# A change to a kernel

A Trainium2 kernel in Tile. Each change is traced through the code before it is run; then its result is given, and at the end why.

## The inputs

From the reference program:

~~~python
D_MODEL = 1024
BATCH = 1
SEQ = 2048
DEPTH = 1
CTX_LEN = 256
GRID_W = 64
RET_HEADS = 4
RET_DK = 128
RET_DV = 128
RET_CHUNK = 128
RET_W = RET_HEADS * RET_DV
RET_SCALE = RET_DK ** -0.5
ATT_HEADS = 8
ATT_KV_HEADS = 2
ATT_GROUP = ATT_HEADS // ATT_KV_HEADS
ATT_HD = 64
ATT_W = ATT_HEADS * ATT_HD
ATT_SCALE = ATT_HD ** -0.5
Q_BLOCK = 128
MIX_W = RET_W + ATT_W
D_FF = 4 * D_MODEL
ROPE_BASE = 10000.0
EPS = 1e-6
RQ_OFF = 0
RK_OFF = RQ_OFF + RET_HEADS * RET_DK
RV_OFF = RK_OFF + RET_HEADS * RET_DK
RG_OFF = RV_OFF + RET_W
AQ_OFF = RG_OFF + RET_W
AK_OFF = AQ_OFF + ATT_W
AV_OFF = AK_OFF + ATT_KV_HEADS * ATT_HD
D_IN = AV_OFF + ATT_KV_HEADS * ATT_HD
SPLIT_IDX = [RK_OFF, RV_OFF, RG_OFF, AQ_OFF, AK_OFF, AV_OFF]
kernel_name = "hybrid_retention_gqa_dit_layer"
_drawn_inputs = setup_inputs
def setup_inputs(seed: int = 0) -> dict:
    key = jax.random.key(seed)
    ks = jax.random.split(key, 17)
    f32 = jnp.float32
    nrm = lambda k, shape, s: jax.random.normal(k, shape, f32) * s
    base_rate = -(5.0 + jnp.arange(RET_HEADS, dtype=f32)) * np.float32(np.log(2.0))
    return {
        "x": nrm(ks[0], (BATCH, SEQ, D_MODEL), 1.0),
        "c": nrm(ks[1], (BATCH, D_MODEL), 1.0),
        "ctx": nrm(ks[2], (BATCH, CTX_LEN, D_MODEL), 1.0),
        "c_ctx": nrm(ks[3], (D_MODEL,), 1.0),
        "w_mod": nrm(ks[4], (DEPTH, D_MODEL, 6 * D_MODEL), 0.01),
        "b_mod": nrm(ks[5], (DEPTH, 6 * D_MODEL), 0.02),
        "norm1_g": 1.0 + nrm(ks[6], (DEPTH, D_MODEL), 0.02),
        "norm2_g": 1.0 + nrm(ks[7], (DEPTH, D_MODEL), 0.02),
        "w_in": nrm(ks[8], (DEPTH, D_MODEL, D_IN), D_MODEL ** -0.5),
        "w_out": nrm(ks[9], (DEPTH, MIX_W, D_MODEL), MIX_W ** -0.5),
        "ret_log_rate": base_rate[None, None, :] + nrm(ks[10], (DEPTH, 2, RET_HEADS), 0.05),
        "ret_gn_g": 1.0 + nrm(ks[11], (DEPTH, RET_W), 0.02),
        "q_norm_g": 1.0 + nrm(ks[12], (DEPTH, ATT_HD), 0.02),
        "k_norm_g": 1.0 + nrm(ks[13], (DEPTH, ATT_HD), 0.02),
        "w_ff1": nrm(ks[14], (DEPTH, D_MODEL, D_FF), D_MODEL ** -0.5),
        "w_ff2": nrm(ks[15], (DEPTH, D_FF, D_MODEL), D_FF ** -0.5),
        "final_norm_g": 1.0 + nrm(ks[16], (D_MODEL,), 0.02),
    }
def setup_inputs(seed=0):
    import zlib
    import numpy as np
    out = dict(_drawn_inputs(seed))
    spreads = {}
    factors = {'ctx': 4.538,
     'c_ctx': 7.475,
     'norm1_g': 8.0,
     'norm2_g': 8.0,
     'ret_gn_g': 8.0,
     'q_norm_g': 8.0,
     'k_norm_g': 8.0,
     'final_norm_g': 2.86}
    for name, (base, spread) in spreads.items():
        noise = np.random.default_rng([zlib.crc32(name.encode()), seed]).standard_normal(out[name].shape)
        drawn = base * np.exp(spread * noise) if base else spread * noise
        out[name] = jnp.asarray(drawn.astype(out[name].dtype))
    for name, factor in factors.items():
        out[name] = (out[name] * factor).astype(out[name].dtype)
    return out
~~~

## The kernel

This version passes the check below. Parts that the changes do not touch are left out, as marked.

~~~python
import math
from contextlib import ExitStack
import numpy as np
import concourse.bass as bass
import concourse.tile as tile
from concourse import mybir
from concourse._compat import with_exitstack
from concourse.masks import make_identity
F32 = mybir.dt.float32
F32R = mybir.dt.float32r
F16 = mybir.dt.float16
BF16 = mybir.dt.bfloat16
# ... lines 13 to 15 left out
AX = mybir.AxisListType
PSUM = bass.MemoryType.PSUM
DRAM = bass.MemoryType.DRAM
P = 128
D = 1024
KT = D // P
SEQ = 2048
CTX = 256
NT = SEQ // P
# ... lines 25 to 28 left out
HD = 64
DFF = 4096
EPS = 1e-6
# ... lines 32 to 36 left out
C_RQ, C_RK, C_RV, C_RG, C_AQ, C_AKV = 0, 512, 1024, 1536, 2048, 2560
# ... lines 38 to 42 left out
def layer_kernel(ctx: ExitStack, tc: tile.TileContext, a: dict, out: bass.AP):
    nc = tc.nc
    mm = nc.tensor.matmul
    const = ctx.enter_context(tc.tile_pool(name="const", bufs=1, reuse_waits="tile"))
# ... lines 47 to 49 left out
    def split(hi, lo, src, eng=None):
        nc.scalar.activation(hi, src, AF.Copy)
        (eng or nc.vector).tensor_tensor(lo, src, f32(hi), op=ALU.subtract)
    def split16(hi, lo, src, eng=None):
        nc.scalar.activation(hi, src, AF.Copy)
        (eng or nc.vector).tensor_tensor(lo, src, hi, op=ALU.subtract)
    half = const.tile([P, 8], F32, name="half")
    nc.gpsimd.memset(half, -0.5)
    def rsqrt(pool, src, n, scale, tag):
        v, y = (pool.tile([P, 8], F32, name=f"r{x}_{tag}", tag=f"r{x}")[:, :n] for x in "vy")
        nc.gpsimd.tensor_scalar(v, src, scale, EPS, op0=ALU.mult, op1=ALU.add)
        nc.gpsimd.tensor_tensor(y, v, half[:, :n], op=ALU.pow)
        return y
    def scratch(name, n, shape, dtype=F32):
        return [dram.tile(shape, dtype, name=f"{name}{i}", tag=f"{name}{i}") for i in range(n)]
    rk_d = scratch("rk", NK, [P, 512])
    rv_d = scratch("rv", NK, [P, 512])
    rg_d = scratch("rg", NT, [P, 512])
    aq_d = scratch("aq", NT, [P, 2, 4, P], F16)
    qt_d = scratch("qt", NT, [P, 512])
    kt_d = scratch("kt", NT, [P, 512])
    av_d = dram.tile([P, 2, NK, HD], F32, name="av", tag="av")
    sf_d = scratch("sf", NT, [P, 512])
    vm_d = dram.tile([P], F32, name="vm", tag="vm")
    sm_d = dram.tile([P, 6], F32, name="smd", tag="smd")
# ... lines 75 to 81 stand in the diff
    s1 = const.tile([P, 2, KT], F32, name="s1")
    a2 = const.tile([P, KT], F32, name="a2")
    s2 = const.tile([P, KT], F32, name="s2")
# ... lines 85 to 91 stand in the diff
        nc.vector.tensor_scalar_max(x, x, 1e-15)
        nc.vector.tensor_single_scalar(x.bitcast(I32), x.bitcast(I32), 0x7F800000, op=ALU.bitwise_and)
    keep = ctx.enter_context(ExitStack())
    kp = keep.enter_context(tc.tile_pool(name="kp", bufs=1, reuse_waits="tile"))
    ks = kp.tile([P, 2, NK * P], F16, name="ks")
    wv = kp.tile([P, 2, NK, VW + 1], F16, name="wv")
# ... lines 98 to 101 left out
    class Group:
        def __init__(self, n, t, g):
            self.n, self.t, self.g = n, t, g
            self.p, self.hi, self.lo, self.s, self.m = {}, {}, {}, {}, {}
        def load(self, pool=None, tag="qr", bufs=4):
            self.qr = (pool or qp).tile([P, 2, 4, P], F16, name="qr", tag=tag, bufs=bufs)
# ... lines 108 to 124 left out
        def maximum(self, i):
            h, r = i // 9, i % 9
            m = self.m.pop(i)
            if r < 8:
                src, dst = m, self.nm[:, h, r // 4, r % 4 : r % 4 + 1]
            else:
                src, dst = m.rearrange("p (e k) -> p e k", e=2), self.nm[:, h, :, 4]
# ... lines 132 to 137 left out
        def turn(self):
# ... lines 139 to 143 left out
        def rows2(self):
            lo = self.qr[96:, 1]
# ... lines 146 to 156 left out
        def cast(self, j):
            hi = self.hi[j] = pp.tile([P, 2, 512], F16, name="phi", tag="phi")
            nc.scalar.activation(hi, self.p[j], AF.Copy)
        def low(self, j, i=None):
            if i in (None, 0):
                self.lo[j] = pp.tile([P, 2, 512], F16, name="plo", tag="plo")
            lo, p, hi = self.lo[j], self.p[j], self.hi[j]
# ... lines 164 to 167 left out
        def values(self, j):
# ... lines 169 to 172 left out
            hi, lo = self.hi.pop(j), self.lo.pop(j)
# ... lines 174 to 188 left out
        def combine(self, ats):
            if self.g == 0:
                ats[self.t] = room_tile("ma")
            at = ats[self.t][:, 4 * HD * self.g : 4 * HD * (self.g + 1)]
# ... lines 193 to 197 left out
    with ExitStack() as st:
        xp = st.enter_context(tc.tile_pool(name="xp", bufs=4, reuse_waits="tile"))
        tp = st.enter_context(tc.tile_pool(name="tp", bufs=2, reuse_waits="tile"))
        hp = st.enter_context(tc.tile_pool(name="hp", bufs=6, reuse_waits="tile"))
        wp = st.enter_context(tc.tile_pool(name="wp", bufs=6, reuse_waits="tile"))
        sg = st.enter_context(tc.tile_pool(name="sg", bufs=3, reuse_waits="tile"))
        op = st.enter_context(tc.tile_pool(name="op", bufs=2, reuse_waits="tile"))
        sm = st.enter_context(tc.tile_pool(name="sm", bufs=3, reuse_waits="tile"))
        one = st.enter_context(tc.tile_pool(name="one", bufs=1, reuse_waits="tile"))
        psM = st.enter_context(tc.tile_pool(name="psM", bufs=1, space=PSUM, reuse_waits="tile"))
        psT = st.enter_context(tc.tile_pool(name="psT", bufs=2, space=PSUM, reuse_waits="tile"))
        psO = st.enter_context(tc.tile_pool(name="psO", bufs=5, space=PSUM, reuse_waits="tile"))
# ... lines 210 to 226 left out
            def __init__(self, q, b):
                self.q, self.w = q, {}
                self.b = b[:, q % 2 * self.W : (q % 2 + 1) * self.W]
# ... lines 230 to 267 left out
            def add(i, k):
                w = x.pop((i, k))
                if k == 0:
                    x["acc"] = one.tile([P, 512], F32, name="macc", tag="mb")
                for r in range(2):
                    c, acc = cc[:, k + r, :1], x["acc"]
                    if k + r == 0:
                        nc.vector.tensor_scalar_mul(acc, w[:, r], c)
                    else:
                        nc.vector.scalar_tensor_tensor(acc, w[:, r], c, acc, op0=ALU.mult, op1=ALU.add)
                if (i, k) != (1, KT - 2):
                    load(*((i, k + 2) if k + 2 < KT else (1, 0)))
# ... lines 280 to 282 left out
                    x["ps"] = psM.tile([P, 512], F32, name="mps", tag="mps")
# ... lines 284 to 314 left out
            ss = sm.tile([P, k], F32, name="ss", tag=f"ss{k}", bufs=2)
# ... lines 316 to 319 left out
                junk = tp.tile([P, D], BF16, name="junk", tag="junk", bufs=1)
# ... lines 321 to 356 left out
            hi = wp.tile([P, 2, 512], F32R, name="whi", tag="whi")
            lo = wp.tile([P, 2, 512], F32R, name="wlo", tag="wlo")
# ... lines 359 to 362 left out
        g2 = one.tile([P, 2, 2, HD], F32, name="g2")
# ... lines 364 to 380 left out
            t1 = op.tile([P, 512], F32, name="t1", tag="t1")
            t2 = op.tile([P, 512], F32, name="t2", tag="t2")
# ... lines 383 to 409 left out
        later = []
        def post(col, kind, i, ps):
# ... lines 412 to 419 left out
                y = op.tile([P, 512], F32, name="ys", tag="ys")
# ... lines 421 to 446 left out
                y = op.tile([P, 512], F32, name="ys", tag="ys")
# ... lines 448 to 457 left out
                y = op.tile([P, 512], F32, name="ys", tag="ys")
# ... lines 459 to 472 left out
            else:
# ... lines 474 to 489 left out
                def turn(kn=kn):
# ... lines 491 to 495 left out
        def value_parts():
# ... lines 497 to 513 left out
            def scale():
# ... lines 515 to 539 left out
        def ff_scales():
            x = {}
            def spread():
                w = xp.tile([P, D], F32, name="fs", tag="x", bufs=6)
# ... lines 544 to 558 left out
            def scales():
                b = x["b"] = sm.tile([P, 16], F32, name="fsb", tag="fsb", bufs=1)
                nc.vector.tensor_reduce(
                    b[:, 10:16], x["m"].rearrange("p (q a) -> p a q", a=6), axis=AX.X, op=ALU.max
                )
                nc.vector.tensor_copy(b[:, :4], b[:, 10:14])
                w1, w2, ma, ms, h, c = (b[:, i : i + 1] for i in range(6))
                nc.vector.scalar_tensor_tensor(h, ma, 32.0, ms, op0=ALU.mult, op1=ALU.add)
                nc.vector.tensor_scalar_mul(h, h, 1.001)
                nc.vector.tensor_tensor(c, ma, ms, op=ALU.add)
                nc.vector.scalar_tensor_tensor(c, w1, 1025.0, c, op0=ALU.mult, op1=ALU.mult)
                for v in (w1, w2, h, c):
                    binade(v)
                nc.vector.reciprocal(b[:, 6:7], h)
                nc.vector.tensor_scalar_mul(b[:, 6:7], b[:, 6:7], 4096.0)
                for v in (a2, s2):
                    nc.vector.tensor_scalar_mul(v, v, b[:, 6:7])
                nc.vector.reciprocal(sc1, w1)
                nc.vector.tensor_scalar_mul(sc1, sc1, 4096.0)
                nc.vector.reciprocal(b[:, 7:8], c)
# ... lines 579 to 593 stand in the diff
                nc.vector.tensor_reduce(m, g, axis=AX.X, op=ALU.max, apply_absolute_value=True)
                for v in (w, y, m):
                    binade(v)
                nc.vector.tensor_scalar_mul(y, y, 2.0**-10)
                nc.vector.tensor_tensor(gns[:, 0:1], y, y, op=ALU.mult)
# ... lines 599 to 602 left out
                nc.vector.reciprocal(t, sco)
                for i, v in enumerate((y, inv)):
                    h = xp.tile([P, D], F32, name="fh", tag="x", bufs=6)
                    nc.vector.tensor_scalar(h, g, t, v, op0=ALU.mult, op1=ALU.mult)
                    nc.sync.dma_start(g1_d[i].unsqueeze(0), h[:1])
            return [spread, scales, output_scales]
        def decay_tables():
            x = {}
            def load():
                x["rel"] = xp.tile([P, 4, P], F32, name="rel", tag="x", bufs=6)
                nc.sync.dma_start(x["rel"], a["rel"])
                w = x["w"] = xp.tile([P, D], F32, name="dw", tag="x", bufs=6)
                nc.sync.dma_start(w[:, :8], a["ret_log_rate"][0].rearrange("a b -> (a b)").partition_broadcast(P))
                nc.sync.dma_start(w[:, 8:10], a["pos"])
            def rates():
                w = x["w"]
                lr, u, w1, ln, z, zz, lg, big = (w[:, 8 * i : 8 * i + 8] for i in (0, 2, 3, 4, 5, 6, 7, 8))
# ... lines 620 to 648 left out
            def rest():
# ... lines 650 to 667 left out
        def products(ps, h, w, width, ks):
            hi, lo = h
            for k in ks:
                wh, wl = (x[:, k % 2, :width] for x in w[k // 2])
# ... lines 672 to 674 left out
        def start():
# ... lines 676 to 678 left out
            pairs = [load_x(G[i : i + 2]) for i in range(0, len(G), 2)]
            hs, w, begun, raw = new_h(G), [], {}, []
# ... lines 681 to 720 left out
        hs, w, begun = start()
# ... lines 722 to 779 left out
        for fn in later:
            fn()
    attn = ctx.enter_context(ExitStack())
    side = ctx.enter_context(ExitStack())
    def pool(stack, name, bufs=1, **kw):
        return stack.enter_context(tc.tile_pool(name=name, bufs=bufs, reuse_waits="tile", **kw))
# ... lines 786 to 791 left out
    sm = pool(side, "sm2", 3, side="right")
    xp = pool(side, "wx", 2, side="right")
    banks = ctx.enter_context(ExitStack())
# ... lines 795 to 810 left out
    def bank(i, shape=(P, 4, P)):
        return psX.tile(list(shape), F32, name=f"bank{i}", tag=f"bank{i}")
    events = {}
    def on(k, phase, fn, *args):
        events.setdefault((k, phase), []).append((fn, args))
    def run(k, phase):
        for fn, args in events.pop((k, phase), ()):
# ... lines 818 to 823 left out
        while what not in settled:
            link()
    def rsqrt_chain(src, n, scale, tag, chain=chain, eps=EPS):
        v, y = (sm.tile([P, n], F32, name=f"c{x}_{tag}", tag=f"c{x}_{tag}") for x in "vy")
        chain.append(lambda: nc.gpsimd.tensor_scalar(v, src, scale, eps, op0=ALU.mult, op1=ALU.add))
        chain.append(lambda: nc.gpsimd.tensor_tensor(y, v, half[:, :n], op=ALU.pow))
        return y
# ... lines 831 to 868 left out
    def room_tile(tag, dtype=F32, shape=(P, 512)):
        return rp.tile(list(shape), dtype, name=tag, tag=tag, bufs=BUFS.get(tag, 1))
# ... lines 871 to 911 left out
            nc.vector.tensor_tensor(new("at", c), x.pop(("ps", c)), dT, op=ALU.mult)
# ... lines 913 to 944 left out
            nc.gpsimd.tensor_tensor(o, o, x["gate", c], op=ALU.mult)
# ... lines 946 to 988 left out
    rest = []
    def rest_steps(n):
        for _ in range(min(n, len(rest))):
            fn, *args = rest.pop(0)
            fn(*args)
# ... lines 994 to 998 left out
        def fetch(k, n):
            w = xp.tile([P, 2, 512], F32, name="wos", tag="xr", bufs=3)
            src = a["w_out"][0, k * P : (k + 2) * P, n * 512 : (n + 1) * 512]
            nc.sync.dma_start(w, src.rearrange("(k p) n -> p k n", p=P))
            w_[k, n], w_[k + 1, n] = w[:, 0], w[:, 1]
        def gate(k, n):
            g = w_["g", k // 4][:, n * 512 : (n + 1) * 512]
            nc.gpsimd.tensor_tensor(w_[k, n], w_[k, n], g, op=ALU.mult)
        def part(k, n, i):
            c = slice(n * 512, (n + 1) * 512)
            if i == 0:
                nc.scalar.activation(wo[:, k, 0, c], w_[k, n], AF.Copy)
            else:
                nc.vector.tensor_tensor(wo[:, k, 1, c], w_[k, n], wo[:, k, 0, c], op=ALU.subtract)
# ... lines 1013 to 1023 left out
    def output_tile(t, k, last):
# ... lines 1025 to 1032 left out
                nc.tensor.transpose(y["ps"][:, q], src[:, q * P : (q + 1) * P], ident)
        def part(w, i):
            y[w, i] = room_tile(w + "hl"[i], F16, (P, 4, P))
            if i == 0:
                nc.scalar.activation(y[w, 0], y["ps"], AF.Copy)
            else:
                nc.vector.tensor_tensor(y[w, 1], y["ps"], y[w, 0], op=ALU.subtract)
        def product(n, k):
# ... lines 1041 to 1043 left out
            hi, lo = y[w, 0][:, k % 4], y[w, 1][:, k % 4]
            wh, wl = (wo[:, k, i, n * 512 : (n + 1) * 512] for i in range(2))
# ... lines 1046 to 1048 left out
        def add(n):
            c = slice(n * 512, (n + 1) * 512)
            xc = y["x"][:, c]
            nc.vector.scalar_tensor_tensor(xc, y["acc", n], sco, xc, op0=ALU.mult, op1=ALU.add)
        def square(n):
            if n == 0:
                y["ss"] = sm.tile([P, 2], F32, name="ss", tag="ss")
            c = slice(n * 512, (n + 1) * 512)
            junk = xp.tile([P, 512], F32, name="junk", tag="u")
            nc.scalar.activation(junk, y["x"][:, c], AF.Square, accum_out=y["ss"][:, n : n + 1])
        def store_x():
            nc.sync.dma_start(x1_d[t], y["x"])
        def root():
            ss = y["ss"]
# ... lines 1063 to 1071 left out
                nc.tensor.transpose(y["ps"][:, i], y["x"][:, (4 * q + i) * P : (4 * q + i + 1) * P], ident)
# ... lines 1073 to 1075 left out
            nc.vector.tensor_tensor(u, y["ps"], bc(a2[:, s].unsqueeze(2), [P, 4, P]), op=ALU.mult)
# ... lines 1077 to 1092 left out
        for j, at in enumerate(places):
# ... lines 1094 to 1096 left out
        made = k + places[15] + 1
# ... lines 1098 to 1100 left out
        on(made + 1, "late", root)
        on(made + 4, "late", norm)
        if last:
            for q in range(2):
                rest.extend([(f, q) for f in (transpose_x, modulate, shift_, store_h)])
            return made, made + 5
        for q in range(2):
            at = k + (31 if t == 1 else 27) + q
            on(at, "pe", transpose_x, q)
            on(at + 1, "early", modulate, q)
            on(at + 1, "late", shift_, q)
            on(at + 2, "dma", store_h, q)
        return made, at + 3
    halves = [list(range(NT - 1, NT // 2 - 1, -1)), list(range(NT // 2 - 1, -1, -1))]
    def h_pair(hf, j):
        x = {}
        def fetch(g):
            w = xp.tile([P, KT, P], F32, name="hb", tag="hb", bufs=2)
            nc.sync.dma_start(w, h2_d[halves[hf][j + 4 * g]])
            x[f"b1{g + 1}"], x[f"b2{g + 1}"] = w[:, :4], w[:, 4:]
        def add(to, p, q, at=None):
# ... lines 1122 to 1141 stand in the diff
    done = attention()
    retention(24)
    output_weights(44)
    for n, t in enumerate(range(NT - 1, -1, -1)):
        made_at, last = output_tile(t, R0 + 43 + RF * n, n == NT - 1)
        if t in halves[0][4:]:
# ... lines 1148 to 1342 stand in the diff
                run(k, phase)
# ... lines 1344 to 1437 stand in the diff
    def freqs(n):
        return (np.float32(10000.0) ** (-np.arange(n, dtype=f) / f(n))).astype(f)
    ang = (t[:, None] * freqs(64)).astype(f)
    c, s = np.cos(ang).astype(f), np.sin(ang).astype(f)
    ret = np.stack([np.concatenate([c, c], 1), np.concatenate([-s, s], 1)], 1)
    row = np.repeat(np.arange(SEQ // 64, dtype=f), 64)
    col = np.tile(np.arange(64, dtype=f), SEQ // 64)
# ... lines 1445 to 1482 left out
~~~

## The check

Each version is built for the chip and then run in the instruction-level simulator with its race detector on. The run must end, and the outputs must be finite and agree with the reference within bounds. A version can fail by a data race, a semaphore race, a deadlock, NaN or inf, wrong values, a read of memory that it has not written, or a refusal by the build. The simulator fills memory that was never written with NaN and refuses most reads of bytes that still belong to an earlier tile. Tile gives a tile its slot at its first write; tiles of one tag take their slots in the order in which the code first writes them, while other ready work may be reordered; a deadlock over slots is found when the kernel is built.

## Change 1, to the kernel above

~~~diff
--- before.py
+++ after.py
@@ -75,7 +75,9 @@
     g1_d = [dram.tile([D], F32, name=f"g1d{i}", tag=f"g1d{i}") for i in range(2)]
     h2_d = scratch("h2", NT, [P, KT, P])
     x1_d = scratch("x1", NT, [P, D])
-    hf_d = [scratch(f"hf{i}", 7, [P, 2, 4, 512], F16) for i in range(2)]
+    hf_d = scratch("hf", 7, [P, 2, 4, 512], F16)
+    u_d = [scratch(f"u{i}", 2, [4, P, 4, 4, P]) for i in range(4)]
+    wf_d = [scratch(f"wf{i}", 7, [P, 4, 2, 512], F16) for i in range(4)]
     gs_d = dram.tile([D], F32, name="gs", tag="gs")
     gate_d = [dram.tile([D], F32, name=f"gate{r}", tag=f"gate{r}") for r in range(2)]
     a1 = const.tile([P, 2, KT], F32, name="a1")
@@ -85,7 +87,7 @@
     wmx = const.tile([P, 88], F32, name="wmx")
     sc1 = const.tile([P, 1], F32, name="sc1")
     scu = const.tile([P, 1], F32, name="scu")
-    sc2 = const.tile([P, 1], F32, name="sc2")
+    scw = const.tile([P, 1], F32, name="scw")
     gns = const.tile([P, 2], F32, name="gns")
     sco = const.tile([P, 1], F32, name="sco")
     def binade(x):
@@ -579,15 +581,13 @@
                 nc.vector.tensor_scalar_mul(b[:, 7:8], b[:, 7:8], 64.0)
                 nc.vector.tensor_tensor(scu, h, w1, op=ALU.mult)
                 nc.vector.scalar_tensor_tensor(scu, scu, 2.0**-24, b[:, 7:8], op0=ALU.mult, op1=ALU.mult)
-                g, m = x["g", 1], b[:, 8:9]
-                nc.vector.tensor_reduce(m, g, axis=AX.X, op=ALU.max, apply_absolute_value=True)
-                binade(m)
-                nc.vector.scalar_tensor_tensor(w2, m, 2.0, w2, op0=ALU.mult, op1=ALU.mult)
-                nc.vector.reciprocal(m, w2)
-                nc.vector.tensor_scalar(g, g, m, 8192.0, op0=ALU.mult, op1=ALU.mult)
+                nc.vector.reciprocal(scw, w2)
+                nc.vector.tensor_scalar_mul(scw, scw, 4096.0)
+                g, t = x["g", 1], b[:, 8:9]
+                nc.vector.tensor_tensor(t, c, c, op=ALU.mult)
+                nc.vector.tensor_scalar_mul(t, t, 2.0**-24)
+                nc.vector.tensor_scalar(g, g, t, w2, op0=ALU.mult, op1=ALU.mult)
                 nc.sync.dma_start(gs_d.unsqueeze(0), g[:1])
-                nc.vector.tensor_tensor(sc2, c, c, op=ALU.mult)
-                nc.vector.scalar_tensor_tensor(sc2, sc2, 2.0**-25, w2, op0=ALU.mult, op1=ALU.mult)
             def output_scales():
                 b, g = x["b"], x["g", 0]
                 w, y, m, t = (b[:, i : i + 1] for i in (14, 15, 8, 9))
@@ -1122,20 +1122,24 @@
             x[to] = x[at] if at else xp.tile([P, 4, P], F32, name="hs", tag="hu", bufs=3)
             nc.gpsimd.tensor_tensor(x[to], x[p], x[q], op=ALU.subtract)
         def form(i, w):
+            if hf == 1:
+                f = hs[1, i][:, :, :, j * P : (j + 1) * P]
+                split16(f[:, 0], f[:, 1], x[w], nc.gpsimd if i % 2 else nc.vector)
+                return
             f = xp.tile([P, 2, 4, P], F16, name="hp", tag="hp", bufs=2)
             split16(f[:, 0], f[:, 1], x[w], nc.gpsimd)
             x["made"] = i, f
         def store():
             if "made" in x:
                 i, f = x.pop("made")
-                nc.sync.dma_start(hf_d[hf][i][:, :, :, j * P : (j + 1) * P], f)
+                nc.sync.dma_start(hf_d[i][:, :, :, j * P : (j + 1) * P], f)
         steps = [(fetch, 0), (fetch, 1), (add, "t1", "b12", "b11"), (form, 0, "b11"), (add, "t2", "b22", "t1")]
         steps += [(form, 5, "t1"), (add, "t3", "b22", "b12", "b12"), (form, 1, "t2"), (add, "t4", "b21", "t2", "t1")]
         steps += [(form, 3, "b21"), (form, 2, "t3"), (form, 6, "b22"), (form, 4, "t4")]
         def step(fn, *at):
             store()
             fn(*at)
-        return [lambda at=at: step(*at) for at in steps] + [store]
+        return [lambda at=at: step(*at) for at in steps] + [store] * (hf == 0)
     for i in range(3):
         on(18 + i, "begin", more_keys, 0, i)
         on(26 + 4 * i, "late", more_keys, 1, i)
@@ -1148,195 +1152,355 @@
             for i, step in enumerate(h_pair(0, 11 - t)):
                 on(last + (2 + i if i < 2 else 4 + 2 * i), "dma" if i < 2 else "late", step)
     FB = 256
-    NF = FB // P
     NB = DFF // FB
-    NM = NT // 2
-    ff = {}
+    AHEAD = 6
+    ITEMS = [(b, (0,)) for b in range(AHEAD)] + [(b, (0, 1)) for b in range(AHEAD, NB)]
+    ITEMS += [(b, (1,)) for b in range(AHEAD)]
+    PLACE = {b % NB: ((b - AHEAD) // 4, (b - AHEAD) % 4) for b in range(AHEAD, AHEAD + NB)}
+    ff = {"job": 0}
     early_ff = ctx.enter_context(ExitStack())
     late_ff = ctx.enter_context(ExitStack())
+    class Ring:
+        def __init__(self, *slots):
+            self.slots, self.n = [], 0
+            for slot in slots:
+                self.extend(*slot)
+        def extend(self, pool, tag, n):
+            self.slots += [(pool, tag, n)] * n
+            self.n = 0
+        def tile(self, shape, dtype, name):
+            pool, tag, n = self.slots[self.n % len(self.slots)]
+            self.n += 1
+            return pool.tile(list(shape), dtype, name=name, tag=tag, bufs=n)
+    hs = {}
     def open_early():
         attn.close()
         keep.close()
-        ff["h"] = pool(early_ff, "fh", 7)
-        ff["w1"] = pool(early_ff, "fw", 7)
-        ff["r"] = pool(early_ff, "fr")
-        ff["ps1"] = pool(early_ff, "fp1", 4, space=PSUM)
+        ff["h"] = [pool(early_ff, "fh0", 7)]
+        ff["w"] = Ring((pool(early_ff, "fw"), "w", 7))
+        ff["r"] = Ring((pool(early_ff, "fr"), "r", 6))
+        ff["ps"] = Ring((pool(early_ff, "fp1", space=PSUM), "p", 4))
     def open_late():
         room.close()
-        ff["w2"] = pool(late_ff, "fw2", 4, side="right")
-        ff["s"] = pool(late_ff, "fs", 4, side="right")
-        ff["up"] = pool(late_ff, "fq", 6, side="right")
-        ff["a"] = pool(late_ff, "fa", 8, side="right")
-        ff["x"] = pool(late_ff, "fx", 1, side="right")
+        ff["h"].append(pool(late_ff, "fh1", 7, side="right"))
+        ff["w"].extend(pool(late_ff, "fw2", side="right"), "w", 3)
+        ff["r"].extend(pool(late_ff, "fr2", side="right"), "r", 5)
+        ff["ps"].extend(pool(late_ff, "fp2", space=PSUM), "p", 2)
         ff["sm"] = pool(late_ff, "fsm", 2, side="right")
-        ff["ps2"] = [pool(late_ff, "fp2", 2, space=PSUM)]
         one = pool(late_ff, "f1", 1, side="right")
         ff["g2"] = one.tile([P, D], F32, name="g2b")
         nc.sync.dma_start(ff["g2"], gs_d.partition_broadcast(P))
         ff["fg"] = one.tile([P, D], F32, name="fgb")
         nc.sync.dma_start(ff["fg"], a["final_norm_g"].partition_broadcast(P))
-    raw1, w1, w2, hs = {}, {}, {}, {}
-    def fetch_w1(b):
-        f0 = b % NB * FB
+        for i in range(7):
+            hs[1, i] = ff["h"][1].tile([P, 2, 4, 512], F16, name="hf", tag="hf")
+    raw1, w1 = {}, {}
+    def fetch_w1(n):
+        if n >= len(ITEMS):
+            return
+        f0 = ITEMS[n][0] * FB
         for i in range(2):
             w = xp.tile([P, D], F32, name="w1r", tag="xr", bufs=3).rearrange("p (k n) -> p k n", k=4)
             src = a["w_ff1"][0, i * 512 : (i + 1) * 512, f0 : f0 + FB]
             nc.sync.dma_start(w, src.rearrange("(k p) n -> p k n", p=P))
             for j in range(2):
-                raw1[b, f"a{j + 1}{i + 1}"] = w[:, :, j * P : (j + 1) * P]
-    def sum_w1(b, to, x, y, op):
-        s = raw1[b, to] = xp.tile([P, 4, P], F32, name="w1s", tag="w1s", bufs=4)
-        nc.gpsimd.tensor_tensor(s, raw1[b, x], raw1[b, y], op=op)
+                raw1[n, f"a{j + 1}{i + 1}"] = w[:, :, j * P : (j + 1) * P]
+    def sum_w1(n, to, x, y, op):
+        if n < len(ITEMS):
+            s = raw1[n, to] = xp.tile([P, 4, P], F32, name="w1s", tag="w1s", bufs=4)
+            nc.gpsimd.tensor_tensor(s, raw1[n, x], raw1[n, y], op=op)
     SUMS1 = [("s1", "a21", "a22", ALU.add), ("s2", "s1", "a11", ALU.subtract)]
     SUMS1 += [("s3", "a11", "a21", ALU.subtract), ("s4", "a12", "s2", ALU.subtract)]
     FORMS1 = ["a11", "s2", "s3", "a12", "a22", "s1", "s4"]
-    def form_w1(b, i):
-        w = w1[b, i] = ff["w1"].tile([P, 2, 4, P], F16, name="w1f", tag="w1f")
-        src = raw1[b, FORMS1[i]]
-        nc.scalar.activation(w[:, 0], src, AF.Copy, scale=sc1)
-        nc.vector.scalar_tensor_tensor(w[:, 1], src, sc1, w[:, 0], op0=ALU.mult, op1=ALU.subtract)
-    queue2 = [(b, i, n) for b in range(2 * NB) for i in range(NF) for n in range(2)]
-    fetched, made = [], []
-    first2 = {}
-    def fetch_first():
-        for i in range(NF):
-            first2[i] = xp.tile([P, D], F32, name="w2r", tag="hb", bufs=2)
-            nc.sync.dma_start(first2[i], a["w_ff2"][0, i * P : (i + 1) * P, :])
-        for n in range(2):
-            first2["g", n] = xp.tile([P, 512], F32, name="g2h", tag="hu", bufs=3)
-            nc.sync.dma_start(first2["g", n], gs_d[n * 512 : (n + 1) * 512].partition_broadcast(P))
-    def gate_first(i, n):
-        w = first2[i][:, n * 512 : (n + 1) * 512]
-        nc.gpsimd.tensor_tensor(w, w, first2["g", n], op=ALU.mult)
-    def fetch_w2():
-        if len(fetched) < 2 * NF:
-            fetched.append(None)
-        elif len(fetched) < len(queue2):
-            b, i, n = queue2[len(fetched)]
-            f0 = b % NB * FB
-            w = ff["s"].tile([P, 512], F32, name="ws", tag="ws")
-            c = slice(n * 512, (n + 1) * 512)
-            nc.sync.dma_start(w, a["w_ff2"][0, f0 + i * P : f0 + (i + 1) * P, c])
-            fetched.append(w)
-    def make_w2(ahead=2):
-        if len(made) == len(queue2):
-            return
-        while len(fetched) < min(len(made) + 1 + ahead, len(queue2)):
-            fetch_w2()
-        b, i, n = queue2[len(made)]
-        c = slice(n * 512, (n + 1) * 512)
-        w = fetched[len(made)] if b else first2[i][:, c]
-        made.append(None)
-        if n == 0:
-            w2[b, i] = [ff["w2"].tile([P, D], F16, name=f"w2{x}", tag=f"w2{x}") for x in ("hi", "lo")]
-        hi, lo = w2[b, i]
-        if b:
-            nc.gpsimd.tensor_tensor(w, w, ff["g2"][:, c], op=ALU.mult)
-        split16(hi[:, c], lo[:, c], w)
-    def fetch_h(hf, i):
-        h = hs[i] = ff["h"].tile([P, 2, 4, 512], F16, name="hf", tag="hf")
-        nc.sync.dma_start(h, hf_d[hf][i])
-    us, pu = {}, {}
-    accs = []
-    def up_part(b, i, k):
+    def form_w1(n, i):
+        if n < len(ITEMS):
+            w = w1[n, i] = ff["w"].tile([P, 2, 4, P], F16, "w1f")
+            src = raw1.pop((n, FORMS1[i])) if i > 2 else raw1[n, FORMS1[i]]
+            nc.scalar.activation(w[:, 0], src, AF.Copy, scale=sc1)
+            nc.vector.scalar_tensor_tensor(w[:, 1], src, sc1, w[:, 0], op0=ALU.mult, op1=ALU.subtract)
+    def fetch_h(i):
+        h = hs[0, i] = ff["h"][0].tile([P, 2, 4, 512], F16, name="hf", tag="hf")
+        nc.sync.dma_start(h, hf_d[i])
+    pu = {}
+    stores = []
+    def up_part(n, i, hf, k):
         if k == 0:
-            pu[i] = ff["ps1"].tile([P, 512], F32, name="pu", tag="pu")
-        whi, wlo = (w1[b, i][:, x, k] for x in range(2))
-        hi, lo = (hs[i][:, x, k] for x in range(2))
-        mm(pu[i], whi, hi, start=k == 0, stop=False)
-        mm(pu[i], whi, lo, start=False, stop=False)
-        mm(pu[i], wlo, hi, start=False, stop=k == 3)
-    def new_r(name):
-        return ff["r"].tile([P, 512], F32, name=name, tag="v" if name == "v" else "r", bufs=1 if name == "v" else 5)
-    rs = {}
-    def relu(f, tg):
-        r = rs[f, tg]
-        nc.scalar.activation(r, r, AF.Relu, scale=scu)
-        nc.gpsimd.tensor_tensor(r, r, r, op=ALU.mult)
-    def up_split(f, tg):
-        us[f, tg] = [ff["up"].tile([P, 512], F16, name=f"u{x}", tag=f"u{x}") for x in ("hi", "lo")]
-        split16(*us[f, tg], rs.pop((f, tg)))
-    def up_out(i):
-        ps = pu.pop(i)
+            pu[hf, i] = ff["ps"].tile([P, 512], F32, "pu")
+        whi, wlo = (w1[n, i][:, x, k] for x in range(2))
+        hi, lo = (hs[hf, i][:, x, k] for x in range(2))
+        mm(pu[hf, i], whi, hi, start=k == 0, stop=False)
+        mm(pu[hf, i], whi, lo, start=False, stop=False)
+        mm(pu[hf, i], wlo, hi, start=False, stop=k == 3)
+    def up_out(n, i, hf):
+        ps = pu.pop((hf, i))
+        def new_r():
+            return ff["r"].tile([P, 512], F32, "r")
         def add(to, x):
             nc.vector.tensor_tensor(to, ps, x, op=ALU.add)
             return to
+        def done(r, f, tg):
+            nc.scalar.activation(r, r, AF.Relu, scale=scu)
+            nc.gpsimd.tensor_tensor(r, r, r, op=ALU.mult)
+            stores.append((ff["job"], ITEMS[n][0], hf, 2 * tg + f, r))
         if i == 0:
-            pu["v"] = new_r("v")
-            nc.scalar.activation(pu["v"], ps, AF.Copy)
+            pu[hf, "v"] = new_r()
+            nc.scalar.activation(pu[hf, "v"], ps, AF.Copy)
         elif i == 1:
-            pu["q"] = add(new_r("q"), pu["v"])
+            pu[hf, "q"] = add(new_r(), pu[hf, "v"])
         elif i == 2:
-            rs[1, 0] = add(new_r("w"), pu["q"])
+            pu[hf, "w"] = add(new_r(), pu[hf, "q"])
         elif i == 3:
-            rs[0, 0] = add(new_r("r"), pu["v"])
-            relu(0, 0)
+            done(add(new_r(), pu[hf, "v"]), 0, 0)
         elif i == 4:
-            pu["w"] = rs[1, 0]
-            rs[1, 0] = add(new_r("r"), pu["w"])
-            relu(1, 0)
+            done(add(new_r(), pu[hf, "w"]), 1, 0)
         elif i == 5:
-            rs[1, 1] = add(pu["w"], pu["w"])
-            relu(1, 1)
-            add(pu["q"], pu["q"])
+            done(add(pu[hf, "w"], pu[hf, "w"]), 1, 1)
+            add(pu[hf, "q"], pu[hf, "q"])
         elif i == 6:
-            rs[0, 1] = add(pu["q"], pu["q"])
-            relu(0, 1)
-    SPLIT_AFTER = {4: (0, 0), 5: (1, 0), 7: (1, 1), 10: (0, 1)}
-    FORMS_AT = [(0, 0), (1, 0), (3, 0), (5, 0)]
-    def down(b, m, n, acc):
-        c = slice(n * 512, (n + 1) * 512)
-        ps = ff["ps2"][(2 * m + n) // 2 % len(ff["ps2"])].tile([P, 512], F32, name="pd", tag="pd")
-        for f in range(NF):
-            uh, ul = (x[:, m % 4 * P : (m % 4 + 1) * P] for x in us[b, f, m // 4])
-            wh, wl = (x[:, c] for x in w2[b, f])
-            mm(ps, uh, wh, start=f == 0, stop=False)
-            mm(ps, uh, wl, start=False, stop=False)
-            mm(ps, ul, wh, start=False, stop=f == NF - 1)
-        nc.vector.scalar_tensor_tensor(acc[:, c], ps, sc2, acc[:, c], op0=ALU.mult, op1=ALU.add)
-    def load_acc(t):
-        acc = ff["a"].tile([P, D], F32, name="acc", tag="acc")
-        nc.sync.dma_start(acc, x1_d[t])
-        return acc
-    def square(acc, ss):
-        junk = ff["x"].tile([P, D], BF16, name="junk", tag="junk")
-        nc.scalar.activation(junk[:, : acc.shape[1]], acc, AF.Square, accum_out=ss)
-    def finish(t, acc, r, spread=False, c=slice(0, D)):
-        def whole():
-            nc.vector.scalar_tensor_tensor(acc[:, c], acc[:, c], r, ff["fg"][:, c], op0=ALU.mult, op1=ALU.mult)
-        def part():
-            nc.scalar.activation(acc[:, c], acc[:, c], AF.Copy, scale=r)
-            nc.gpsimd.tensor_tensor(acc[:, c], acc[:, c], ff["fg"][:, c], op=ALU.mult)
+            done(add(pu[hf, "q"], pu[hf, "q"]), 0, 1)
+    def store_u():
+        _, b, hf, blk, r = stores.pop(0)
+        rd, slot = PLACE[b]
+        dst = u_d[rd][hf][:, :, blk, slot].rearrange("q p t -> p q t")
+        nc.sync.dma_start(dst, r.rearrange("p (q t) -> p q t", q=4))
+    def w2_steps(b):
+        x = {}
+        rd, slot = PLACE[b]
+        def fetch(f):
+            w = xp.tile([P, D], F32, name="w2r", tag="hb", bufs=2)
+            nc.sync.dma_start(w, a["w_ff2"][0, b * FB + f * P : b * FB + (f + 1) * P, :])
+            x[f"b{f + 1}1"], x[f"b{f + 1}2"] = w[:, :512], w[:, 512:]
+        def add(to, p, q, at=None):
+            x[to] = x[at] if at else xp.tile([P, 512], F32, name="w2s", tag="hu", bufs=3)
+            nc.gpsimd.tensor_tensor(x[to], x[p], x[q], op=ALU.subtract)
+        def form(i, w):
+            f = xp.tile([P, 2, 512], F16, name="w2f", tag="hp", bufs=2)
+            nc.scalar.activation(f[:, 0], x[w], AF.Copy, scale=scw)
+            nc.vector.scalar_tensor_tensor(f[:, 1], x[w], scw, f[:, 0], op0=ALU.mult, op1=ALU.subtract)
+            x["made"] = i, f
         def store():
-            nc.sync.dma_start(out[0, t * P : (t + 1) * P, c], acc[:, c])
-        return [part if spread else whole, store]
+            if "made" in x:
+                i, f = x.pop("made")
+                nc.sync.dma_start(wf_d[rd][i][:, slot], f)
+        steps = [(add, "t1", "b12", "b11"), (form, 0, "b11"), (add, "t2", "b22", "t1")]
+        steps += [(form, 5, "t1"), (add, "t3", "b22", "b12", "b12"), (form, 2, "t2"), (add, "t4", "b21", "t2", "t1")]
+        steps += [(form, 1, "b21"), (form, 3, "t3"), (form, 6, "b22"), (form, 4, "t4")]
+        def step(fn, *at):
+            store()
+            fn(*at)
+        return [lambda f=f: fetch(f) for f in range(2)] + [lambda at=at: step(*at) for at in steps] + [store]
     def prelude(k0):
         on(k0 - 8, "dma", fetch_w1, 0)
         on(k0 - 2, "late", sum_w1, 0, *SUMS1[0])
         on(k0 - 1, "late", sum_w1, 0, *SUMS1[1])
         on(k0, "begin", open_early)
         for i in range(7):
-            on(k0 + i // 2, "dma", fetch_h, 0, i)
+            on(k0 + i // 2, "dma", fetch_h, i)
             on(k0 + 2 + 2 * i, "late", form_w1, 0, i)
         on(k0, "late", sum_w1, 0, *SUMS1[2])
         on(k0 + 3, "late", sum_w1, 0, *SUMS1[3])
         on(k0 + 16, "dma", fetch_w1, 1)
-        on(k0 + 18, "dma", fetch_first)
-        for i in range(NF):
-            for n in range(2):
-                on(k0 + 27 + 2 * i + n, "late", gate_first, i, n)
         for i in range(4):
             for k in range(4):
-                on(k0 + 14 + 4 * i + k, "pe", up_part, 0, i, k)
-            on(k0 + 17 + 4 * i, "late", up_out, i)
-            on(k0 + 24 + 2 * i, "late", sum_w1, 1, *SUMS1[i])
-    def up_split_of(b, f, tg):
-        up_split(f, tg)
-        us[b, f, tg] = us.pop((f, tg))
+                on(k0 + 14 + 4 * i + k, "pe", up_part, 0, i, 0, k)
+            on(k0 + 17 + 4 * i, "late", up_out, 0, i, 0)
+            on(k0 + 20 + 2 * i, "late", sum_w1, 1, *SUMS1[i])
+            on(k0 + 22 + 3 * i, "late", form_w1, 1, i)
     on(made_at + 1, "begin", open_late)
     prelude(done)
     PHASES = ("begin", "scores", "piece", "maximum", "early", "exp", "cast", "low", "chain", "pe", "values")
     PHASES += ("late", "dma")
+    def up_jobs():
+        pairs = [step for j in range(4) for step in h_pair(1, j)]
+        later = [step for b in PLACE for step in w2_steps(b)]
+        owed = 0.0
+        for n, (b, halves_) in enumerate(ITEMS):
+            both = len(halves_) == 2
+            if 1 in halves_:
+                rest_steps(len(rest))
+                while pairs:
+                    pairs.pop(0)()
+            last0 = max(m for m, (_, h) in enumerate(ITEMS) if 0 in h)
+            for i in range(4 if n == 0 else 0, 7):
+                for hf in halves_:
+                    for k in range(4):
+                        up_part(n, i, hf, k)
+                    ff["job"] += 1
+                    while stores and stores[0][0] < ff["job"] - 1:
+                        store_u()
+                    if hf == halves_[-1]:
+                        if n > 0 and i < 4:
+                            sum_w1(n + 1, *SUMS1[i])
+                        if n > 0 or i > 3:
+                            form_w1(n + 1, i)
+                        if i == 4:
+                            fetch_w1(n + 2)
+                    up_out(n, i, hf)
+                    if rest:
+                        rest_steps(2)
+                    elif pairs:
+                        pairs.pop(0)()
+                        if pairs and i % 2:
+                            pairs.pop(0)()
+                    elif later and n > AHEAD - 1:
+                        owed += 1.5
+                        while later and owed >= 1:
+                            owed -= 1
+                            later.pop(0)()
+                    if n == last0 + 1:
+                        fetch_w2(0, i)
+                    if n == len(ITEMS) - 1:
+                        prepare(0, i - 1)
+            if n == len(ITEMS) - 2:
+                assert not later, len(later)
+                for blk in RAW:
+                    fetch_u(0, blk)
+                fetch_y(0)
+        while later:
+            later.pop(0)()
+        while stores:
+            store_u()
+        prepare(0, 6)
+    PAIRS = [(rd, hf, q) for rd in range(4) for hf in range(2) for q in range(4)]
+    RAW = (2, 3, 0, 1)
+    NAMES = ("a11", "a12", "a21", "a22")
+    FORMS2 = ("a11", "a12", "s2", "s3", "a22", "s1", "s4")
+    w2, uf, raw2, ys = {}, {}, {}, {}
+    rings = {}
+    def fetch_w2(rd, i):
+        w = w2[rd, i] = ff["h"][rd % 2].tile([P, 4, 2, 512], F16, name="w2", tag="hf")
+        nc.sync.dma_start(w, wf_d[rd][i])
+    def fetch_u(p, blk):
+        if p < len(PAIRS):
+            rd, hf, q = PAIRS[p]
+            if "raw" not in rings:
+                rings["raw"] = Ring((xp, "w1s", 4), (xp, "hu", 3))
+                rings["sum"] = Ring((xp, "hp", 2), (xp, "u", 2))
+                rings["y"] = Ring((xp, "xr", 3), (xp, "hb", 2))
+            w = raw2[p, NAMES[blk]] = rings["raw"].tile([P, 4, P], F32, "ur")
+            nc.sync.dma_start(w, u_d[rd][hf][q, :, blk])
+    def tiles_of(p):
+        _, hf, q = PAIRS[p]
+        return halves[hf][q], halves[hf][q + 4]
+    def fetch_y(p):
+        if p < len(PAIRS):
+            for g, t in enumerate(tiles_of(p)):
+                y = ys[p, g] = rings["y"].tile([P, D], F32, "y")
+                nc.sync.dma_start(y, x1_d[t])
+    def sum_u(p, to, x, y, op, at=None):
+        s = raw2[p, to] = raw2[p, at] if at else rings["sum"].tile([P, 4, P], F32, "us")
+        nc.gpsimd.tensor_tensor(s, raw2[p, x], raw2[p, y], op=op)
+    def prepare(p, i):
+        if p >= len(PAIRS) or i < 0:
+            return
+        if i == 0:
+            sum_u(p, "s1", "a21", "a22", ALU.add)
+            sum_u(p, "s2", "s1", "a11", ALU.subtract)
+        if i == 1:
+            sum_u(p, "s3", "a11", "a21", ALU.subtract, "a21")
+        if i == 3:
+            sum_u(p, "s4", "a12", "s2", ALU.subtract, "s2")
+        u = uf[p, i] = ff["w"].tile([P, 2, 4, P], F16, "uf")
+        split16(u[:, 0], u[:, 1], raw2[p, FORMS2[i]])
+    def down(p, i):
+        rd = PAIRS[p][0]
+        ps = pu[i] = ff["ps"].tile([P, 512], F32, "pd")
+        u, w = uf.pop((p, i)), w2[rd, i]
+        for b in range(4):
+            mm(ps, u[:, 0, b], w[:, b, 0], start=b == 0, stop=False)
+            mm(ps, u[:, 0, b], w[:, b, 1], start=False, stop=False)
+            mm(ps, u[:, 1, b], w[:, b, 0], start=False, stop=b == 3)
+    xs_ = {}
+    gates = []
+    def down_out(p, i):
+        ps = pu.pop(i)
+        def add(x, to=None):
+            to = to if to is not None else ff["r"].tile([P, 512], F32, "d")
+            nc.vector.tensor_tensor(to, ps, xs_[x], op=ALU.add)
+            return to
+        if i == 0:
+            xs_["x"] = ff["r"].tile([P, 512], F32, "d")
+            nc.scalar.activation(xs_["x"], ps, AF.Copy)
+        elif i == 1:
+            gates.append((p, 0, 0, add("x")))
+        elif i == 2:
+            xs_["u2"] = add("x")
+        elif i == 3:
+            xs_["u3"] = add("u2")
+        elif i == 4:
+            gates.append((p, 1, 0, add("u3")))
+        elif i == 5:
+            gates.append((p, 1, 1, add("u3", xs_["u3"])))
+            add("u2", xs_["u2"])
+        elif i == 6:
+            gates.append((p, 0, 1, add("u2", xs_["u2"])))
+    sums = {}
+    def gate(fast=False):
+        p, g, n, c = gates.pop(0)
+        s = slice(n * 512, (n + 1) * 512)
+        y = ys[p, g][:, s]
+        eng = nc.vector if fast else nc.gpsimd
+        eng.tensor_tensor(c, c, ff["g2"][:, s], op=ALU.mult)
+        eng.tensor_tensor(y, y, c, op=ALU.add)
+        if PAIRS[p][0] < 3:
+            if (g, n) in ((1, 1), (0, 1)):
+                written.append((p, g))
+            return
+        if n == 0:
+            sums[p, g] = ff["sm"].tile([P, 2], F32, name="ss", tag=f"ss{g}")
+        junk = ff["sm"].tile([P, 512], BF16, name="junk", tag="junk", bufs=1)
+        nc.scalar.activation(junk, y, AF.Square, accum_out=sums[p, g][:, n : n + 1])
+        if n == 1:
+            ending(p, g)
+    written = []
+    def write():
+        p, g = written.pop(0)
+        nc.sync.dma_start(x1_d[tiles_of(p)[g]], ys.pop((p, g)))
+    def ending(p, g):
+        ss, y, t = sums.pop((p, g)), ys.pop((p, g)), tiles_of(p)[g]
+        rest.append((lambda: nc.vector.tensor_tensor(ss[:, :1], ss[:, :1], ss[:, 1:], op=ALU.add),))
+        steps = []
+        r = rsqrt_chain(ss[:, :1], 1, 1.0 / D, "e", steps)
+        rest.extend((step,) for step in steps)
+        def whole(c):
+            nc.vector.scalar_tensor_tensor(y[:, c], y[:, c], r, ff["fg"][:, c], op0=ALU.mult, op1=ALU.mult)
+        def store(c):
+            nc.sync.dma_start(out[0, t * P : (t + 1) * P, c], y[:, c])
+        if p == len(PAIRS) - 1:
+            for i in range(2):
+                c = slice(i * 512, (i + 1) * 512)
+                rest.extend([(whole, c), (store, c)])
+        else:
+            c = slice(0, D)
+            rest.extend([(whole, c), (lambda: None,), (store, c)])
+    def down_jobs():
+        for i in range(7):
+            fetch_w2(1, i)
+        for blk in RAW:
+            fetch_u(1, blk)
+        for p, (rd, hf, q) in enumerate(PAIRS):
+            final = p == len(PAIRS) - 1
+            for i in range(7):
+                down(p, i)
+                prepare(p + 1, i)
+                if i in (2, 3, 4, 5):
+                    fetch_u(p + 2, RAW[i - 2])
+                rest_steps(3)
+                if i == 5:
+                    fetch_y(p + 1)
+                while gates and not final:
+                    gate()
+                down_out(p, i)
+                if final:
+                    while gates:
+                        gate(i > 4)
+                if written and i in (1, 2):
+                    write()
+                if (hf, q) == (1, 3) and rd in (0, 1):
+                    fetch_w2(rd + 2, i)
+        while gates:
+            gate(True)
+        rest_steps(len(rest))
     with tc.manual_schedule():
         for k in range(min(events)[0], max(made_at + 1, last) + 1):
             for phase in PHASES:
@@ -1344,94 +1508,8 @@
                 if phase in ("maximum", "low", "late"):
                     link()
         assert not events and not chain
-        def roots(ss, ms):
-            steps = []
-            r = rsqrt_chain(ss[:, ms[0] : ms[-1] + 1], len(ms), 1.0 / D, f"e{len(ms)}", steps)
-            rest.extend((step,) for step in steps)
-            return {m: r[:, i : i + 1] for i, m in enumerate(ms)}
-        def ending(ss, ms):
-            r = roots(ss, ms)
-            def fetch(m):
-                accs[m] = load_acc(halves[1][m])
-            for m in ms:
-                rest.extend((step,) for step in finish(halves[0][m], accs[m], r[m]))
-            rest.extend((lambda: None,) for _ in range(4))
-            rest.extend((fetch, m) for m in ms)
-        def last_ending(ss, m):
-            if m == NM - 1:
-                nc.vector.tensor_tensor(ss[:, m : m + 1], ss[:, m : m + 1], ss[:, m + 1 :], op=ALU.add)
-            ms = {2: range(3), 4: (3, 4), 6: (5, 6), 7: (7,)}[m]
-            r = roots(ss, ms)
-            how = [(i, i == 4, slice(0, D)) for i in ms]
-            c = [slice(i * D // 2, (i + 1) * D // 2) for i in range(2)]
-            if m >= NM - 2:
-                how = [*how[:-1], (m, m < NM - 1, c[0]), (m, False, c[1])]
-            steps = [finish(halves[1][i], accs[i], r[i], spread, c) for i, spread, c in how]
-            rest.extend((step,) for steps in zip(*steps) for step in steps)
-        pairs = [step for j in range(4) for step in h_pair(1, j)]
-        LATE = (6, 7)
-        for i in range(4 * NF):
-            fetch_w2()
-        for b in range(2 * NB):
-            turn, final = b == NB - 1, b == 2 * NB - 1
-            if turn or final:
-                ss = ff["sm"].tile([P, NM + 1], F32, name="ss", tag="ss")
-            jobs = [("up", i) for i in range(7) if b or i > 3]
-            if b:
-                jobs += [("down", b - 1, m, n) for m in LATE for n in range(2)]
-            jobs += [("down", b, m, n) for m in range(NM) for n in range(2) if final or m not in LATE]
-            for i, (what, *at) in enumerate(jobs, 0 if b else 4):
-                if what == "up":
-                    for k in range(4):
-                        up_part(b, i, k)
-                    if b < 2 * NB - 1:
-                        if i < 4:
-                            sum_w1(b + 1, *SUMS1[i])
-                        if i < 3 or b == 0:
-                            form_w1(b + 1, i if b else i - 4)
-                    up_out(i)
-                    if i in SPLIT_AFTER:
-                        up_split_of(b, *SPLIT_AFTER[i])
-                    if b == 0:
-                        accs.extend(load_acc(t) for t in halves[0][2 * i - 8 : 2 * i - 6])
-                        for _ in range(2 if i == 4 else 1):
-                            make_w2(0)
-                    if turn:
-                        fetch_h(1, i)
-                    rest_steps(len(rest) if final else 4 if b else (0, 2, 2)[i - 4])
-                    continue
-                bb, m, n = at
-                if b == 0 and i == 7:
-                    accs.extend(load_acc(t) for t in halves[0][6:])
-                down(bb, m, n, accs[m])
-                if i in SPLIT_AFTER:
-                    up_split_of(b, *SPLIT_AFTER[i])
-                if final and m == NM - 1 and bb == b:
-                    square(accs[m][:, n * 512 : (n + 1) * 512], ss[:, m + n : m + n + 1])
-                if b < 2 * NB - 1 and (m, n) in FORMS_AT and bb == b:
-                    form_w1(b + 1, FORMS_AT.index((m, n)) + 3)
-                if bb == b and (m, n) == (2, 0) and b < 2 * NB - 2:
-                    fetch_w1(b + 2)
-                rest_steps((6 if m <= 5 else 2) if final else 3 if b else 1)
-                if pairs and b and n == 0:
-                    pairs.pop(0)()
-                if n == 1 and (b == NB and bb < b or turn and bb == b):
-                    square(accs[m], ss[:, m : m + 1])
-                    if m % 2:
-                        ending(ss, (m - 1, m))
-                if n == 0 or bb < b:
-                    continue
-                if m in (1, 2, 3, 4):
-                    make_w2()
-                if final and m < NM - 1:
-                    square(accs[m], ss[:, m : m + 1])
-                if final and m in (2, 4, 6, 7):
-                    last_ending(ss, m)
-            if b == 0:
-                banks.close()
-                ff["ps2"].append(pool(late_ff, "fp3", 2, space=PSUM))
-        assert not pairs
-        rest_steps(len(rest))
+        up_jobs()
+        down_jobs()
 def _constants():
     f = np.float32
     t = np.arange(SEQ, dtype=f)
~~~

### Trace

1. Hunks in order.
   - DRAM: `hf_d` becomes one set; `u_d` (4 rounds x 2 halves) and `wf_d` (4 x 7) are new.
   - Const: `sc2` becomes `scw`, same size.
   - `scales`: `scw`, `t` in `b[:, 8:9]`, a new factor in `g` to `gs_d`.
   - `h_pair`: half 1 splits straight into `hs[1, i]`, with no trailing store.
   - Pools: `Ring` over tags; `fh0`, `fw`, `fr`, `fp1`, `fh1`, `fw2`, `fr2`, `fp2`.
   - Up: 22 `ITEMS`, results to `u_d`; `w2_steps` fills `wf_d`.
   - Down: 32 `PAIRS`, seven products each, accumulating through `x1_d`.
   - The old block loop and `banks.close()` go.

2. Scales. `b[:, 7:8]` is 64/c and folds into `scu`, so stored u is u·4096/c². W2 is multiplied by 4096/w2, so a product carries 2^24/(c²·w2). `g` is multiplied by c²·2^-24 and by `w2`, the exact inverse. `output_scales` later reuses column 8 as `m`, after `t` has been read. Could fp16 overflow? `binade` rounds down, so scaled W2 is below 8192, and the largest Winograd combination (four terms) is below 32768. Scaled u is at most 128² even if all 1024 terms align at the maximum; the drawn normal data lies orders of magnitude lower, so a sum of four stays far from 65504.

3. Up algebra. The order is a11·b11, s2·t2, s3·t3, a12·b21, a22·t4, s1·t1, s4·b22. `t4 = b21 - t2`, so i=4 adds. Block (1,0) is made at i=4 in a new tile, (1,1) in place at i=5, then q gains s1·t1, and i=6 gives (0,1). These are Winograd's four outputs. `blk = 2 * tg + f` matches `NAMES`: a11, a12, a21, a22 with rows as token group and columns as f.

4. Down algebra. `FORMS2` is a11, a12, s2, s3, a22, s1, s4. `w2_steps` forms index 0 b11, 1 b21, 2 t2, 3 t3, 4 t4, 5 t1, 6 b22, which pair correctly. `t3` overwrites b12 after t1 has read it; `t4` overwrites t1 after `form 5`. `down_out` makes (0,0), (1,0), (1,1), (0,1) at i=1, 4, 5, 6. `sum_u` puts s3 over a21 after s1 has used it, and s4 over s2 at i=3, after s2 was formed at i=2.

5. Shapes. `u_d[rd][hf][:, :, blk, slot]` is [4,P,P], rearranged to p q t against `r` as [P,4,P]. The read `[q, :, blk]` gives [P, slot, t]. `wf_d[rd][i][:, slot]` is [P,2,512], and `down` reads `w[:, b, 0]`. `PLACE` runs b=6 to (0,0), 15 to (2,1), 0 to (2,2), 5 to (3,3): all sixteen slots filled.

6. Are `wf_d` and `u_d` written before their reads? `later` has 16·14 = 224 steps. Items 6 to 15 give 14 visits x 1.5 = 210, n=16 gives about 10, n=17 the remainder, so the assert at n=20 holds. Round 0 needs 56 steps, finished around n=8, before `fetch_w2(0, i)` at n=16. `u_d[0][0]` comes from items 6 to 9, stored long before `fetch_u(0, blk)`. Remaining stores drain before `down_jobs`.

7. `pairs` and `hs[1, i]`. `pairs` has 4·13 = 52 steps, starting only once `rest` is empty, so the last tile's `store_h` has been issued. The remainder drains at n=6 before half 1 is read. All four column ranges of each `hs[1, i]` are written by then.

8. `w` slots, 7 then 10. In the prelude `form_w1(1, i)` at k0+22+3i needs the slot of `w1[0, i]`, last read at k0+17+4i: 22/17, 25/21, 28/25, 31/29. At n=0, `form_w1(1, 4)` follows `up_part(0, 4)`. From n=1, `form_w1(2, 0)` takes `w1[1, 0]` after its reads. `prepare(0, 3)` at n=21 takes `w1[21, 0]`, already read. Each wait points backwards in the issue order.

9. `r` slots, 6 then 11. If the reset falls after item 0's four prelude tiles, the eighth `fr` tile (w of item 1, job 6) comes after q of item 0 was appended at job 3 and stored at job 5. With both halves ten tiles go per item: q of half 1 comes round to the ring slot of the preceding q of half 0, appended at job J, stored at J+2 and wanted at J+5. No cycle there.

10. `raw` ring of 7. The fourth fetch for p+2, at i=5, needs p+1's a21, holding s3, last read by `prepare(p+1, 3)`. The other three need p's tiles. `sum` uses two of four per pair. Tags `hp`, `u`, `hu`, `w1s` are all 2 KiB.

11. `y` ring of 5. `fetch_y(p+1)` at i=5 needs p-2's second tile and p-1's first. p-1's are written out at i=1 and i=2, since its last gates run at i=6 and the next i=0. In round 3 the two endings are 12 steps at three per visit, so the second store is out at i=3. `x1_d` is read again eight pairs later, after its write.

12. `w2` tiles. `fetch_w2(rd + 2, i)` follows `down(p, i)` of the last pair of that round, the final reader, in the same seven-slot pool. `fetch_w2(1, i)` follows every half-1 product.

13. PSUM. Four `fp1` plus two `fp2` stand where the same six stood while `banks` was open; the later two-bank growth is gone, so keeping `banks` open is covered. Each group has one start and one stop in its own [P,512] F32 bank, so no `first_mm` clears another's bits, the hazard for which the Trainium skill says the chip gives only wrong numbers. GpSimd touches only SBUF tiles.

14. SBUF. Early pools are unchanged: 56, 14, 12 KiB. Late pools were 16+8+12+32+2+8 = 78 KiB plus small tiles; now 56+6+10+8 = 80, plus 1 KiB junk. Growth is about 3 KiB; the other residents are left out, so the total cannot be formed.

15. Events. The prelude's last event is now done+31 (was done+30), against the loop end `max(made_at + 1, last)`, which is made+5. The values are in omitted lines. No printed line shows a shortfall.

16. Weighing. No fault follows from the printed lines. The riskiest new access is q's slot reuse and the DRAM round trip through `u_d`; `while stores and stores[0][0] < ff["job"] - 1` closes the first and the drain before `down_jobs` the second. Space and the event bound leave some doubt. The forecast is a pass.

Verdict before the run: it passes the check (chance of passing: 77 in 100).

### Result

The version passed the check. It also gave the right result on a Trainium2 chip.

## Why change 1 passed

A near version deadlocked:

~~~text
DeadlockException: Deadlock detected!
Tile r_24944 (needed by I-24945, InstTensorTensor from kernel.py::1239) is waiting for a slot of tag 'r' (without tag= or offset=, a tile's tag is its name) of pool 'fr2' (bufs=5); all of that tag's slots are held by r_24612, r_24860, r_24883, r_24904, r_24926.
Tile pu_25071 (needed by I-25072, InstMatmult from kernel.py::1231) is waiting for a slot of tag 'p' of pool 'fp1' (bufs=4); all of that tag's slots are held by pu_24931, pu_24948, pu_24975, pu_24996.
If the tiles on a line above must be live at the same time, raise bufs= for their tag or give some of them another tag.
[cut]
~~~

From that version to this one (the hunks that bear on the fault; 4 others are left out):

~~~diff
--- before.py
+++ after.py
@@ -1158,5 +1158,5 @@
     ITEMS += [(b, (1,)) for b in range(AHEAD)]
     PLACE = {b % NB: ((b - AHEAD) // 4, (b - AHEAD) % 4) for b in range(AHEAD, AHEAD + NB)}
-    ff = {}
+    ff = {"job": 0}
     early_ff = ctx.enter_context(ExitStack())
     late_ff = ctx.enter_context(ExitStack())
@@ -1242,5 +1242,5 @@
             nc.scalar.activation(r, r, AF.Relu, scale=scu)
             nc.gpsimd.tensor_tensor(r, r, r, op=ALU.mult)
-            stores.append((ITEMS[n][0], hf, 2 * tg + f, r))
+            stores.append((ff["job"], ITEMS[n][0], hf, 2 * tg + f, r))
         if i == 0:
             pu[hf, "v"] = new_r()
@@ -1260,5 +1260,5 @@
             done(add(pu[hf, "q"], pu[hf, "q"]), 0, 1)
     def store_u():
-        b, hf, blk, r = stores.pop(0)
+        _, b, hf, blk, r = stores.pop(0)
         rd, slot = PLACE[b]
         dst = u_d[rd][hf][:, :, blk, slot].rearrange("q p t -> p q t")
@@ -1326,5 +1326,6 @@
                     for k in range(4):
                         up_part(n, i, hf, k)
-                    if len(stores) > 1:
+                    ff["job"] += 1
+                    while stores and stores[0][0] < ff["job"] - 1:
                         store_u()
                     if hf == halves_[-1]:
~~~

The place most likely to break is the `r` ring of 6+5 slots. A finished `r` keeps its slot until `store_u` has read it, so a tile that finds every slot of its tag held, with no other of them freed before its write, waits for that store, and the store must then not itself wait, by data or by its engine's order, for work behind that tile's write. In this version `while stores and stores[0][0] < ff["job"] - 1` issues every entry two jobs after its append, the last two apart, which `while stores` drains at the end. With both halves, `q` of half 1 is appended at an item's job 14 and stored at job 2 of the next. Its ring slot comes round to `w` of half 0 at job 5, which needs that slot when the tag's other slots are held.

The near version had `if len(stores) > 1: store_u()`, which always left one entry behind. That `q` would stay until the next item's job 8, after job 5, which in the deadlocked item needs its slot: likely a cycle, since on `nc.sync` the store of a `w2_steps` form that VectorE makes only behind the blocked `w` is written ahead of it. The message agrees: `r_24944`, an `InstTensorTensor`, finds all five `fr2` slots held, one by the much older `r_24612`. The `p` wait is likely downstream, since `pu_24931` just precedes `r_24944`. Which result `r_24612` holds is not named. The rule comes from the message (a slot must be freed before reuse) and the code's order.

The four other hunks between the two versions are left out above and were not run separately.

The trace in hindsight. Step 9 decided the case: its "appended at job J, stored at J+2 and wanted at J+5" recounts correctly (job 13, job 15, job 18). It counts `q` of half 0, which the near version also stored at job 15; the margin that version lacked is that of `q` of half 1, appended one job later, which the step does not count. Steps 10 and 11 also recount: a raw ring of 7, a `y` ring of 5, 12 ending steps at three per visit. So does step 6: 224 steps, 210 by item 15. Steps 14 and 15 rested on left-out lines; the pass settles both the space and the event bound for this build. The chip result was right as well.

To carry over. When tiles wait in a software list for their store, count for the last entry of a batch whether its store is issued before its ring slot is wanted again; a drain that fires only on a second entry leaves one slot held.
